# A change to a kernel

A Trainium2 kernel in raw Bass. Each change is traced through the code before it is run; then its result is given, and at the end why.

## The inputs

From the reference program:

~~~python
D_MODEL = 1024
BATCH = 1
SEQ = 1024
DEPTH = 2
N_MIXERS = 3
EPS = 1e-6
D_FF = 4 * D_MODEL
MLSTM_HEADS = 4
MLSTM_DV = D_MODEL // MLSTM_HEADS
MLSTM_DQK = MLSTM_DV // 2
MLSTM_CHUNK = 128
GATE_SOFTCAP = 15.0
MLSTM_QK = MLSTM_HEADS * MLSTM_DQK
MLSTM_IN = 2 * MLSTM_QK + 2 * D_MODEL + 2 * MLSTM_HEADS
DIFF_HEADS = 8
DIFF_DH = D_MODEL // (2 * DIFF_HEADS)
DIFF_DV = 2 * DIFF_DH
Q_BLOCK = 128
ROPE_THETA = 10000.0
SSD_INNER = 2 * D_MODEL
SSD_HEADDIM = 64
SSD_HEADS = SSD_INNER // SSD_HEADDIM
SSD_GROUPS = 8
SSD_STATE = 128
SSD_CONV = 4
SSD_CHUNK = 128
SSD_BC = SSD_GROUPS * SSD_STATE
SSD_CONV_DIM = SSD_INNER + 2 * SSD_BC
SSD_IN = SSD_INNER + SSD_CONV_DIM + SSD_HEADS
kernel_name = 'hybrid_mlstm_diffattn_ssd_trunk'
~~~

The reference program's inputs, by name, type and shape:

~~~text
x: float32 [1, 1024, 1024]
ln_mix: float32 [2, 1024]
ln_mlp: float32 [2, 1024]
w_up: float32 [2, 1024, 4096]
w_down: float32 [2, 4096, 1024]
ln_f: float32 [1024]
mlstm_w_in: float32 [1, 1024, 3080]
mlstm_b_gate: float32 [1, 8]
mlstm_norm: float32 [1, 1024]
mlstm_w_out: float32 [1, 1024, 1024]
diff_w_in: float32 [1, 1024, 3072]
diff_lam: float32 [1, 4, 64]
diff_norm: float32 [1, 128]
diff_w_out: float32 [1, 1024, 1024]
ssd_w_in: float32 [0, 1024, 6176]
ssd_conv_w: float32 [0, 4, 4096]
ssd_conv_b: float32 [0, 4096]
ssd_dt_bias: float32 [0, 32]
ssd_A_log: float32 [0, 32]
ssd_D: float32 [0, 32]
ssd_norm: float32 [0, 2048]
ssd_w_out: float32 [0, 2048, 1024]
~~~

## The kernel

This version passes the check below. Parts that the changes do not touch are left out, as marked.

~~~python
import math
import concourse.bass as bass
from concourse import mybir
from contextlib import ExitStack
import numpy as np
D = 1024
S = 1024
P = 128
NT = D // P
HALF = S // 2
NB = S // P
DFF = 4 * D
MH = 4
MV = D // MH
MQ = MV // 2
AH = 8
EPS = 1e-6
# ... lines 18 to 43 left out
        self.engine, self.sem, self.base, self.n = engine, sem, 0, 0
    def link(self, ins):
        ins.then_inc(self.sem, 1)
        self.n += 1
        self.engine.wait_ge(self.sem, self.base + self.n)
    def turn(self, start, index, per):
        self.base, self.n = start + index * per, 0
    def straight(self, start):
        self.base, self.n = start, 0
class Feed:
    def __init__(self, do, total):
        self.do, self.total, self.at = do, total, 0
    def __call__(self, n):
        end = min(self.at + n, self.total)
        self.do(self.at, end)
        self.at = end
def trunk(nc, x, ln_mix, ln_mlp, w_up, w_down, ln_f, m_w_in, m_b, m_norm, m_w_out,
# ... lines 61 to 64 left out
    G_GATE = 0
    G_MIX = [1, 1 + 24 + 8]
# ... lines 67 to 73 stand in the diff
    UNITS = 8
    STAGES = 7
# ... lines 76 to 93 left out
    B_LAYER = B_FIRST + 2 * 5 + 4 * B_UNIT
    def b_at(layer, unit, s, q):
        base = B_LAYER * layer
# ... lines 97 to 112 left out
    def norm_at(e, half=1):
        return e + 1 + (1 if e > 2 or (e == 2 and half == 1) else 0)
    B_LOADS = {}
    for slot in range(3):
# ... lines 117 to 120 left out
    for slot in range(3):
        seq = [(layer, s_) for layer in range(2) for s_ in range(STAGES) if s_ % 3 == slot]
        B_SAVES.update({key: 16 * (i + 1) for i, key in enumerate(seq)})
    hspill = nc.dram_tensor("hspill", [P, NT, S], f32, kind="Internal").ap()
    xs = nc.dram_tensor("xs", [STAGES, P, 2, 4, HALF], f32, kind="Internal").ap()
    with ExitStack() as ctx:
        def sem(name):
            return ctx.enter_context(nc.semaphore(name))
        def sb(name, shape, dt=f32, stack=ctx):
            return stack.enter_context(nc.sbuf_tensor(name, shape, dt))
        h = sb("h", [P, NT, S])
        rstd_bc = sb("rstd_bc", [P, 2, HALF])
        acc = sb("acc", [P, 2, HALF])
        with ExitStack() as s:
            a12d = sb("a12d", [P, 4, HALF], stack=s)
        relu = sb("relu", [P, 2, HALF])
        sq = sb("sq", [P, 2, HALF])
        ident = sb("ident", [P, P])
# ... lines 139 to 144 left out
        small = sb("small", [P, 12, NB])
        rstd = sb("rstd", [P, NB])
        cols = sb("cols", [P, 3, NB, MH])
# ... lines 148 to 163 left out
        a21, h11, lo_high = pair_of("a21", "h11", "one_lo1")
        h12, h21, hi_low = pair_of("h12", "h21", "one_hi0")
# ... lines 166 to 172 stand in the diff
            m_next = sb("m_next", [P, 4, S], stack=s)
            m_cur = sb("m_cur", [P, 4, S], stack=s)
            mo = sb("mo", [P, 2, S], stack=s)
            nm = sb("nm", [P, 2, HALF], stack=s)
            vt = sb("vt", [P, 2, MV + 1], stack=s)
            st = sb("st", [P, 2, MV + 1], stack=s)
            hn = sb("hn", [P, NB, MV + 1], stack=s)
# ... lines 180 to 183 left out
        with ExitStack() as s:
# ... lines 185 to 187 left out
            q_lo = sb("q_lo", [P, 2, S], f32r, stack=s)
            k_st = sb("k_st", [P, 2, S], f32r, stack=s)
            cosb = sb("cosb", [P, S], stack=s)
            sinb = sb("sinb", [P, S], stack=s)
# ... lines 192 to 197 stand in the diff
        A_HI = [a0_hi, w_hi[:, 1], w_hi[:, 0]]
        A_LO = [a0_lo, w_lo[:, 1], w_lo[:, 0]]
# ... lines 200 to 211 left out
        def flat(t):
            return t.rearrange("p a b -> p (a b)")
        sc, gate_in, rows = sq, relu, flat(acc[:, :, :])
        mv_cur, mk_cur, mq_cur = m_cur[:, 0:2], m_cur[:, 2], m_cur[:, 3]
        kw, em, pm, qs = (cb[:, 2 * j:2 * j + 2] for j in range(4))
# ... lines 217 to 224 left out
        ROW = [0, 2, 1, 3, 4]
        mgain = gains[:, 5 * NT:6 * NT]
# ... lines 227 to 230 left out
        aps = ctx.enter_context(nc.psum_tensor("aps", [P, 4, HALF], f32))
        mps = ctx.enter_context(nc.psum_tensor("mps", [P, 2, HALF], f32))
# ... lines 233 to 247 left out
        half_done = sem("half_done")
        evac = sem("evac")
        act_ready = sem("act_ready")
        emit_hi = sem("emit_hi")
        hid_ready = sem("hid_ready")
# ... lines 253 to 264 left out
        ysplit = sem("ysplit")
        xt_done, xt_copied, x_added = sem("xt_done"), sem("xt_copied"), sem("x_added")
# ... lines 267 to 272 stand in the diff
        gate_act, gate_dve = sem("gate_act"), sem("gate_dve")
        gt_done, gates_ready = sem("gt_done"), sem("gates_ready")
        sel_ready, rb_done, nm_ready, cur_ready = sem("sel_ready"), sem("rb_done"), sem("nm_ready"), sem("cur_ready")
        sig_ready = sem("sig_ready")
        a_done, v_ready, e_ready, p_ready = sem("a_done"), sem("v_ready"), sem("e_ready"), sem("p_ready")
        n_done, st_ready, num_out = sem("n_done"), sem("st_ready"), sem("num_out")
        hy_ready = sem("hy_ready")
        hy_done, y_out = sem("hy_done"), sem("y_out")
# ... lines 281 to 287 left out
        on_ready = sem("on_ready")
# ... lines 289 to 293 left out
        def _(sp):
            def load_panel(g, slot, src):
                if g is not None:
                    sp.wait_ge(w_split, g - 2)
                sp.dma_start(w_raw[:, slot], src).then_inc(w_ld[slot], 16)
            def tiles(w, col):
                return w[:, ds(col, P)].rearrange("(t p) n -> p t n", p=P)
# ... lines 301 to 338 left out
            def mixer_loads(layer):
                def six(i, first=False):
                    g = G_MIX[layer] + 6 * i
                    for p in range(6):
# ... lines 343 to 367 left out
                        if first and p == (1 if layer == 0 else 5):
                            sp.wait_ge(act_ready, 32 * layer + 16)
                            sp.dma_start(hspill, h[:, :, :]).then_inc(spilled, 16)
# ... lines 371 to 374 left out
                for p in range(2):
                    g = G_OUT[layer] + p
                    if layer == 1 and p == 1:
                        swap_halves(AH - 1, 0)
                    load_panel(g, g % 2, tiles(w, p * P))
                if layer == 1:
# ... lines 381 to 392 stand in the diff
            def up_block(layer, c, i, j):
# ... lines 394 to 398 left out
            def load_a(name, src):
                sp.dma_start(RAW[name][:, :, :], src).then_inc(raw_ld[name], 16)
            def save_b(layer, s):
                sp.wait_ge(b_ready, b_at(layer, 0, s, 1))
                sp.dma_start(xs[s], b_ring[s % 3][:, :, :, :].bitcast(f32)).then_inc(b_saved[s % 3], 16)
# ... lines 404 to 478 left out
        def _(pool):
# ... lines 480 to 495 left out
            def split(g, slot, use, first=False, piece=NT):
                pool.wait_ge(w_ld[slot], 16 * use)
                if not first:
                    pool.wait_ge(half_done, 2 * (g - 1))
                cuts = [slice(t, t + piece) for t in range(0, NT, piece)]
                for cut in cuts:
                    last = nc.gpsimd.tensor_tensor(w_hi[:, slot, cut], w_raw[:, slot, cut],
                                                   ones[:, :].unsqueeze(1).broadcast_to([P, piece, P]), ALU.mult)
                last.then_inc(pool_chain, 1)
                pool.wait_ge(pool_chain, 4 + g - elsewhere[0])
                for cut in cuts:
                    last = nc.gpsimd.tensor_tensor(w_lo[:, slot, cut], w_raw[:, slot, cut],
                                                   w_hi[:, slot, cut].bitcast(f32), ALU.subtract)
                last.then_inc(w_split, 1)
            split(1, 1, 1, first=True)
            for n in range(2, 2 * NT):
# ... lines 512 to 514 left out
                nc.gpsimd.tensor_tensor(acc[:, n % 2], acc[:, n % 2], sq[:, n % 2], ALU.add).then_inc(x_added, 1)
            split(2, 0, 1)
            def pairs(start, end):
# ... lines 518 to 529 stand in the diff
                        pool.wait_ge(oy_out, 2 * (t + 1))
                    cuts = [(half, slice(c, c + PIECE * P)) for half in range(2) for c in range(0, HALF, PIECE * P)]
# ... lines 532 to 546 stand in the diff
                pool.wait_ge(swapped[j], 64 * hd + 64)
                cuts = [slice(c, c + PIECE * P) for c in range(0, S, PIECE * P)]
# ... lines 549 to 563 left out
            def a_sums(layer, unit):
# ... lines 565 to 574 left out
                for q in range(2):
                    nc.gpsimd.tensor_tensor(half_of(a21, q), half_of(a11, q), half_of(a21, q),
                                            ALU.subtract).then_inc(a_added, 1)
                for q in range(2):
                    pool.wait_ge(a_ready, half_stage(layer, unit, s1_at, q))
                    nc.gpsimd.tensor_tensor(half_of(s_blk, q), half_of(s_blk, q), half_of(a11, q),
                                            ALU.subtract).then_inc(a_added, 1)
                pool.wait_ge(raw_ld[a12], loaded_at_own(layer, unit // 2))
                for q in range(2):
                    pool.wait_ge(a_ready, half_stage(layer, unit, s2_at, q))
                    nc.gpsimd.tensor_tensor(half_of(s_blk, q), half_of(RAW[a12], q), half_of(s_blk, q),
                                            ALU.subtract).then_inc(a_added, 1)
            def mlp(layer):
                for unit in range(2, UNITS):
                    a_sums(layer, unit)
# ... lines 590 to 599 stand in the diff
                    pool.wait_ge(w_split, G_MIX[1] + 2)
                    pool.wait_ge(cs_ld, 32)
                    with pool.Fori(0, AH // 2 - 1) as i:
                        for a in range(2):
                            attention_head(i, a)
                    attention_head(AH // 2 - 1, 0)
# ... lines 606 to 615 stand in the diff
                    rh, rl = piece(hi, k, half), piece(lo, k, half)
                    nc.tensor.matmul(dps[:, half], w_hi[:, slot, k], rh, start=(n == 0), stop=False)
                    nc.tensor.matmul(dps[:, half], w_lo[:, slot, k], rh, start=False, stop=False)
                    last = nc.tensor.matmul(dps[:, half], w_hi[:, slot, k], rl, start=False,
                                            stop=(n == NT - 1))
                    if n in hooks:
                        hooks[n]()
                last.then_inc(half_done, 1)
            def dense(x_in, g0, slot0, start, end):
                for u in range(start, end):
                    p, half, k = u // 16, (u // 8) % 2, u % 8
                    g, slot = g0 + p, (slot0 + p) % 2
# ... lines 628 to 675 left out
            def panels(g, slot0, n, hi, lo, ready=None, base=0, skip=0):
                for p in range(skip, n):
                    for half in range(2):
                        half_panel(g + p, (slot0 + p) % 2, half, hi, lo,
                                   ready if p == 0 else None, base)
            UP_OUT = ["x", "z", "z", "x", "x", "z", "x"]
            DOWN_OUT = ["x", "z", "x", "x", "z", "x", "z"]
# ... lines 683 to 744 left out
            def mlp(layer):
# ... lines 746 to 752 left out
                hooks = {(0, 0, 0): norm_hook}
                if layer == 0:
                    hooks[UNITS - 1, STAGES - 1, 0] = next_hook
                for unit in range(UNITS):
                    for s in range(STAGES):
                        for q in range(2):
                            half_product(layer, unit, s, q, hooks.get((unit, s, q)))
# ... lines 760 to 766 stand in the diff
                return nc.tensor.matmul(dps[:, half], w_hi[:, slot, k], rl, start=False, stop=(k == NT - 1))
            def early_tile(layer, s, half):
                for k in range(EARLY[layer]):
                    if EARLY_AT[layer][k] != s:
                        continue
                    if k == half == 0:
                        pe.wait_ge(w_split, G_OUT[layer])
# ... lines 774 to 789 stand in the diff
                    d, b = s, 2 * (s % 2)
                    if d >= 2:
# ... lines 792 to 797 left out
                if s == 0:
                    pe.wait_ge(gain_ld, 16 * 5)
                    n_rows = 6 * NT + 1
                    nc.tensor.transpose(mps[:, 1, 0:n_rows], gain_rows,
                                        ident[0:n_rows, 0:n_rows]).then_inc(gain_done, 1)
# ... lines 803 to 824 left out
            def broadcast_rows(hd):
                pe.wait_ge(sel_ready, hd + 1)
                for j in range(2):
                    for half in range(2):
# ... lines 829 to 837 stand in the diff
                        c, n, b = s, 8 * hd + s, s % 2
                        tok = slice(c * P, (c + 1) * P)
# ... lines 840 to 849 stand in the diff
                        early(s, 0)
                        c, n, b = s - 1, 8 * hd + s - 1, (s - 1) % 2
                        pe.wait_ge(p_ready, n + 1)
                        pe.wait_ge(v_ready, n + 1)
                        if c >= 1:
                            pe.wait_ge(st_ready, (NB - 1) * hd + c)
                        if c >= 2:
                            pe.wait_ge(num_out, n - 1)
                        last = nc.tensor.matmul(aps[:, 2 + b, 0:MV + 1], pm[:, b], vt[:, b], start=True, stop=(c == 0))
                        if c >= 1:
                            last = nc.tensor.matmul(aps[:, 2 + b, 0:MV + 1], qs[:, b], st[:, b], start=False, stop=True)
                        if c < NB - 1:
                            last = nc.tensor.matmul(mps[:, 0, 0:MV + 1], kw[:, b], vt[:, b], start=True, stop=True)
# ... lines 863 to 868 stand in the diff
                        last = nc.tensor.transpose(aps[:, 2 * j + c // 4, (c % 4) * P:(c % 4 + 1) * P],
                                                   hn[:, c, j * P:(j + 1) * P], ident[:, :])
                last.then_inc(hy_done, 1)
# ... lines 872 to 876 left out
            with pe.Fori(0, MH - 1) as hd:
                feed = Feed(lambda u, v: dense(one, G_MIX[0] + 6 * (hd + 1), G_MIX[0] % 2, u, v), 6 * 16)
                mlstm_core(hd, feed)
# ... lines 880 to 887 stand in the diff
                w = max(P * (m + 1), 2 * P)
                if m == 4 and not first:
                    pe.wait_ge(oy_out, 2 * hd)
                for c in range(2):
# ... lines 892 to 894 left out
                    for o in range(0, w, HALF):
                        e = max(min(w, o + HALF), o + 2 * P)
                        to = aps[:, 2 * c + o // HALF, 0:e - o]
# ... lines 898 to 1002 left out
        def _(act):
# ... lines 1004 to 1008 left out
            def emit(e, d, half, n, ready, value):
                cut = slice(half * HALF, (half + 1) * HALF)
                act.wait_ge(ready, value)
                if e == 0 and n >= 4:
                    act.wait_ge(x_added, n - 3)
                elif e > 0:
                    act.wait_ge(act_ready, n - 1)
                src = h[:, d, cut]
                last = nc.scalar.activation((acc if e == 0 and d == 0 else sq)[:, half], src, ACT.Square)
                if e == 0:
                    last = nc.scalar.activation(piece(one[0], d, half), src, ACT.Copy,
                                                scale=gain[:, ROW[e], d:d + 1])
                elif half == tokens(1):
                    last = nc.scalar.activation(b_ring[d // 4][:, 0, d % 4], src, ACT.Copy,
# ... lines 1023 to 1030 stand in the diff
                        act.wait_ge(oy_out, 2 * (AH - 1) + half + 1)
                    for t in range(EARLY[layer], NT):
                        cut = slice(half * HALF, (half + 1) * HALF)
                        nc.scalar.activation(piece(one[0], t, half), h[:, t, cut], ACT.Copy).then_inc(ysplit, 1)
# ... lines 1035 to 1042 stand in the diff
                unit, j = unit + j // 14, j % 14
                if unit == UNITS:
# ... lines 1045 to 1049 left out
                if name == "s":
                    which = {2: "s1", 3: "s2", 5: "s4"}[s] if up else {1: "s1", 2: "s2", 4: "s4"}[s]
                    act.wait_ge(a_added, added_at(layer, unit, which, q))
# ... lines 1053 to 1060 left out
                elif a >= 1:
                    act.wait_ge(half_done, 2 * (G_OUT[layer] + 6 + a))
                nc.scalar.activation(kt_view(A_HI[a % 3]), half_of(RAW[name], q), ACT.Copy).then_inc(a_hi, 1)
            def b_split(layer, unit, s, q):
                g = stage_of(unit, s)
                if g >= 3:
                    act.wait_ge(hs_done, half_stage(layer, 0, g - 3, 1))
                if 3 <= g < 3 + STAGES:
# ... lines 1069 to 1074 stand in the diff
                    if s == 5:
                        for n in range(2):
                            d = 4 + 2 * q + n
                            last = nc.scalar.activation(to[:, n], h_block(2, 2, q)[:, n], ACT.Copy,
                                                        scale=gain[:, ROW[2 * layer + 1], d:d + 1])
# ... lines 1080 to 1242 left out
            def mlstm_core(hd):
                g = G_MIX[0] + 6 * hd
                act.wait_ge(evac, 2 * (g + 6))
                nc.scalar.activation(mo[:, :, :], mo[:, :, :], ACT.Sigmoid).then_inc(sig_ready, 1)
                act.wait_ge(nm_ready, hd + 1)
                for s in range(NB + 1):
                    if s < NB:
                        c, n, b = s, 8 * hd + s, s % 2
                        act.wait_ge(a_done, n + 1)
                        if c >= 2:
                            act.wait_ge(n_done, n - 1)
                        if c < NB - 1:
                            nc.scalar.activation(kw[:, b], aps[:, b, 0:P], ACT.Copy, scale=cols[:, 2, c, ds(hd, 1)])
                        nc.scalar.activation(vt[:, b, 0:MV], aps[:, b, P:3 * P], ACT.Copy).then_inc(v_ready, 1)
                        if c >= 2:
                            act.wait_ge(p_ready, n - 1)
                        nc.scalar.activation(em[:, b], nm[:, c // 4, (c % 4) * P:(c % 4 + 1) * P], ACT.Exp,
                                             bias=cols[:, 0, c, ds(hd, 1)]).then_inc(e_ready, 1)
                    if s >= 1:
# ... lines 1262 to 1272 stand in the diff
            act.wait_ge(act_ready, 16 * 3)
            act.dma_start(cosb[:, :], cos_t).then_inc(cs_ld, 16)
# ... lines 1275 to 1277 left out
            def split_q(hd, c):
                if c == 0:
                    act.wait_ge(rot_ready, 2 * hd + 1)
                nc.scalar.activation(q_hi[MAP[c], c], a_next[MAP[c], 0], ACT.Copy).then_inc(qk_hi, 1)
            def split_k(hd):
                act.wait_ge(rot_ready, 2 * hd + 2)
                for c in range(2):
                    nc.scalar.activation(k_st[MAP[c], c], a_next[MAP[c], 1], ACT.Copy).then_inc(qk_hi, 1)
# ... lines 1286 to 1346 left out
            for n in range(NB):
                act.wait_ge(ft_done, 2 * n + 2)
                nc.scalar.activation(fout[:, n, HALF:D], out_bank(n, 1), ACT.Copy,
                                     scale=rstd[:, n:n + 1]).then_inc(f_out[1], 1)
        @block.vector
        def _(dve):
            ch = Chain(dve, dve_chain)
            def emit(e, d, half, n):
                cut = slice(half * HALF, (half + 1) * HALF)
                dve.wait_ge(emit_hi, n + 1)
                if e == 0:
                    nc.vector.scalar_tensor_tensor(piece(one[1], d, half), h[:, d, cut], gain[:, ROW[e], d:d + 1],
                                                   piece(one[0], d, half).bitcast(f32), ALU.mult,
                                                   ALU.subtract).then_inc(act_ready, 1)
                    return
                nc.vector.tensor_tensor(acc[:, half], acc[:, half], sq[:, half], ALU.add).then_inc(act_ready, 1)
                if half == tokens(1):
                    ring = b_ring[d // 4]
# ... lines 1365 to 1380 stand in the diff
                dve.wait_ge(ss_done, norm_at(e))
                v, t = scratch(sums[:, 0], 2 * NB)
                ch.link(nc.vector.tensor_scalar(v, sums[:, 0, 0:NB], 0.5 / D, 0.5 * EPS, ALU.mult, ALU.add))
                rsqrt_of_twice(v, rstd[:, :], t).then_inc(rstd_ready, 1)
# ... lines 1385 to 1388 left out
            def norm_half(e, half, sums):
                cut = slice(4 * half, 4 * half + 4)
# ... lines 1391 to 1393 left out
                rsqrt_of_twice(v, rstd[:, cut], t).then_inc(rstd_ready, 1)
            def copy_rstd(e, half):
                dve.wait_ge(bc_done, norm_at(e, half))
                ch.link(nc.vector.tensor_copy(rstd_bc[:, half], aps[:, half]))
            def take(g, half, dst, scale=1.0):
# ... lines 1399 to 1413 stand in the diff
                        dve.wait_ge(ysplit, 2 * LATE[0] * layer + n + 1)
                        nc.vector.tensor_tensor(piece(lo, t, half), h[:, t, cut],
# ... lines 1416 to 1425 stand in the diff
                    if d >= NT - 2:
                        a_rest(layer, 0, d - (NT - 2))
            def a_rest(layer, unit, j):
# ... lines 1429 to 1435 left out
                nc.vector.tensor_tensor(kt_view(A_LO[a % 3]), half_of(RAW[name], q),
                                        kt_view(A_HI[a % 3]).bitcast(f32), ALU.subtract).then_inc(a_ready, 1)
            def b_rest(layer, unit, s, q):
                ring = b_ring[stage_of(unit, s) % 3]
                hi, lo = tiles_of(ring[:, 0], q).bitcast(f32), tiles_of(ring[:, 1], q)
# ... lines 1441 to 1797 left out
            def mlstm_core(hd, feed):
# ... lines 1799 to 1843 left out
                for half in range(2):
                    for j in range(2):
                        cut = slice(half * HALF, (half + 1) * HALF)
                        nc.vector.scalar_tensor_tensor(h[:, ds(2 * hd + j, 1), cut].rearrange("p a b -> p (a b)"),
                                                       aps[:, 2 * j + half], mgain[:, ds(2 * hd + j, 1)],
                                                       mo[:, j, cut], ALU.mult, ALU.mult).then_inc(y_out, 1)
                dve.wait_ge(y_out, 4 * hd + 4)
            PER_HEAD = 5 + RSQRT_LINKS
            start = ch.base + ch.n
            with dve.Fori(0, MH - 1) as hd:
# ... lines 1854 to 1857 left out
                select_rows(hd + 1)
                feed(16)
# ... lines 1860 to 1867 stand in the diff
            ch.link(nc.vector.tensor_tensor(lamc[:, 2:3], lamc[:, 1:2], lamc[:, 0:1], ALU.subtract))
            ch.link(nc.vector.tensor_scalar(lamc[:, 0:1], lamc[:, 2:3], -LAM_INIT, None, ALU.add))
# ... lines 1870 to 1995 left out
~~~

## The check

Each version is built for the chip and then run in the instruction-level simulator with its race detector on. The run must end, and the outputs must be finite and agree with the reference within bounds. A version can fail by a data race, a semaphore race, a deadlock, NaN or inf, wrong values, a read of memory that it has not written, or a refusal by the build. The simulator fills memory that was never written with NaN and refuses most reads of bytes that still belong to an earlier tile.

## Change 1, to the kernel above

~~~diff
--- before.py
+++ after.py
@@ -67,7 +67,8 @@
     G_OUT = [g + 24 for g in G_MIX]
     LATE = [MV // P, 1]
     EARLY = [NT - n for n in LATE]
-    EARLY_AT = [[3, 4, 5, 6, 7, 8], [3, 4, 5, 6, 7, 8, 8]]
+    EARLY_AT = [[1, 2, 3, 4, 5, 6], [3, 4, 5, 6, 7, 8, 8]]
+    IN_RING = [2, 0]
     HID_OUT = [0, 2 * LATE[0]]
     def tokens(role):
         return 2 - role
@@ -166,7 +167,7 @@
         h22, a22d, lo_low = pair_of("h22", "a22d", "one_lo0")
         one = ((hi_low, hi_high), (lo_low, lo_high))
         def piece(t, d, half):
-            return t[d // 4][:, half, d % 4]
+            return t(d, half) if callable(t) else t[d // 4][:, half, d % 4]
         with ExitStack() as s:
             x_tok = sb("x_tok", [P, NB, D], stack=s)
         with ExitStack() as s:
@@ -192,6 +193,12 @@
             ee = sb("ee", [P, 2, S], stack=s)
             at = sb("at", [P, NB, P], stack=s)
         b_ring = [sb(f"b_ring{j}", [P, 2, 4, HALF], f32r) for j in range(3)]
+        def y_parts(layer):
+            def part(which):
+                def at(d, half):
+                    return b_ring[2][:, which, 2 * d + half] if d < IN_RING[layer] else piece(one[which], d, half)
+                return at
+            return part(0), part(1)
         a11 = sb("a11", [P, 4, HALF])
         a0_hi = sb("a0_hi", [P, NT, P], f32r)
         a0_lo = sb("a0_lo", [P, NT, P], f32r)
@@ -267,6 +274,7 @@
         ss_done = sem("ss_done")
         rstd_ready, bc_done = sem("rstd_ready"), sem("bc_done")
         spilled = sem("spilled")
+        first_reloaded = sem("first_reloaded")
         reloaded = [sem("early_reloaded"), sem("late_reloaded")]
         dve_chain, act_chain, pool_chain = sem("dve_chain"), sem("act_chain"), sem("pool_chain")
         lam_sums, lam_exp = sem("lam_sums"), sem("lam_exp")
@@ -381,12 +389,16 @@
                     swap_halves(AH - 1, 1)
                     repeat_q(AH - 1)
                 for t in range(NT):
+                    if layer == 0 and t in (2, 6):
+                        p = 2 + t // 6
+                        load_panel(G_OUT[0] + p, (G_OUT[0] + p) % 2, tiles(w, p * P))
                     if t < EARLY[layer]:
                         sp.wait_ge(y_early, EARLY[0] * layer + t + 1)
                     else:
                         sp.wait_ge(hid_ready, HID_OUT[layer] + LATE[layer] + t - EARLY[layer] + 1)
-                    sp.dma_start(h[:, t], hspill[:, t]).then_inc(reloaded[t >= EARLY[layer]], 16)
-                with sp.Fori(1, 4) as i:
+                    done = first_reloaded if t < IN_RING[layer] else reloaded[t >= EARLY[layer]]
+                    sp.dma_start(h[:, t], hspill[:, t]).then_inc(done, 16)
+                with sp.Fori(2 if layer == 0 else 1, 4) as i:
                     for p in range(2):
                         load_panel(G_OUT[layer] + 2 * i + p, (G_OUT[layer] + p) % 2,
                                    tiles(w, i * (2 * P) + p * P))
@@ -518,12 +530,13 @@
                 with pool.Fori(0, (end - start) // 2) as i:
                     split(start + 2 * i, 1, i + (start + 1) // 2)
                     split(start + 1 + 2 * i, 0, i + (start + 1) // 2)
-            def split_early(layer):
-                hi, lo = one
-                pool.wait_ge(half_done, 2 * G_OUT[layer])
-                if layer == 1:
-                    pool.wait_ge(on_ready, AH - 1)
-                for t in range(EARLY[layer]):
+            def split_early(layer, start, end):
+                hi, lo = y_parts(layer)
+                if start == IN_RING[layer]:
+                    pool.wait_ge(half_done, 2 * G_OUT[layer])
+                    if layer == 1:
+                        pool.wait_ge(on_ready, AH - 1)
+                for t in range(start, end):
                     if layer == 0:
                         pool.wait_ge(y_out, 4 * (t * P // MV + 1))
                     else:
@@ -532,15 +545,15 @@
                     for half, cut in cuts:
                         y = h[:, t, half * HALF + cut.start:half * HALF + cut.stop]
                         last = nc.gpsimd.tensor_tensor(
-                            hi[t // 4][:, half, t % 4, cut].rearrange("p (b c) -> p b c", c=P),
+                            piece(hi, t, half)[:, cut].rearrange("p (b c) -> p b c", c=P),
                             y.rearrange("p (b c) -> p b c", c=P),
                             ones[:, :].unsqueeze(1).broadcast_to([P, PIECE, P]), ALU.mult)
                     last.then_inc(y_early_hi, 1)
                     pool.wait_ge(y_early_hi, EARLY[0] * layer + t + 1)
                     for half, cut in cuts:
                         y = h[:, t, half * HALF + cut.start:half * HALF + cut.stop]
-                        last = nc.gpsimd.tensor_tensor(lo[t // 4][:, half, t % 4, cut], y,
-                                                       hi[t // 4][:, half, t % 4, cut].bitcast(f32), ALU.subtract)
+                        last = nc.gpsimd.tensor_tensor(piece(lo, t, half)[:, cut], y,
+                                                       piece(hi, t, half)[:, cut].bitcast(f32), ALU.subtract)
                     last.then_inc(y_early, 1)
             def rotate(hd, j):
                 x, partner = a_next[:, j], swap[:, j]
@@ -590,10 +603,17 @@
             pairs(3, G_OUT[0])
             for layer in range(2):
                 g = G_OUT[layer]
+                split_early(layer, 0, IN_RING[layer])
                 split(g, 1, (g + 1) // 2)
-                split_early(layer)
+                split_early(layer, IN_RING[layer], EARLY[layer])
                 split(g + 1, 0, (g + 1) // 2)
-                pairs(g + 2, g + 8)
+                if layer == 0:
+                    pool.wait_ge(half_done, 2 * (g + 1) + 1)
+                    split(g + 2, 1, (g + 3) // 2)
+                    split(g + 3, 0, (g + 3) // 2)
+                    pairs(g + 4, g + 8)
+                else:
+                    pairs(g + 2, g + 8)
                 mlp(layer)
                 if layer == 0:
                     elsewhere[0] = 3
@@ -606,10 +626,10 @@
                     attention_head(AH // 2 - 1, 1, more=False)
         @block.tensor
         def _(pe):
-            def half_panel(g, slot, half, hi, lo, ready=None, base=0, hooks={}, order=range(NT)):
+            def half_panel(g, slot, half, hi, lo, ready=None, base=0, hooks={}, order=range(NT), taken=None):
                 if half == 0:
                     pe.wait_ge(w_split, g)
-                pe.wait_ge(evac, 2 * g + half - 1)
+                pe.wait_ge(evac, 2 * g + half - 1 if taken is None else taken)
                 for n, k in enumerate(order):
                     if ready is not None:
                         pe.wait_ge(ready, base + emitted(k, half) + 1)
@@ -760,7 +780,7 @@
                         if unit == s == 0:
                             broadcast_rstd(e, mps)
             def out_tile(layer, half, k):
-                g, slot, (hi, lo) = G_OUT[layer], G_OUT[layer] % 2, one
+                g, slot, (hi, lo) = G_OUT[layer], G_OUT[layer] % 2, y_parts(layer)
                 rh, rl = piece(hi, k, half), piece(lo, k, half)
                 nc.tensor.matmul(dps[:, half], w_hi[:, slot, k], rh, start=(k == 0), stop=False)
                 nc.tensor.matmul(dps[:, half], w_lo[:, slot, k], rh, start=False, stop=False)
@@ -774,16 +794,24 @@
                         pe.wait_ge(evac, 2 * G_OUT[layer])
                     pe.wait_ge(y_early, EARLY[0] * layer + k + 1)
                     out_tile(layer, half, k)
-            def out_product(layer):
+            def late_tiles(layer, half):
+                for k in range(EARLY[layer], NT):
+                    pe.wait_ge(hid_ready, HID_OUT[layer] + LATE[layer] * half + k - EARLY[layer] + 1)
+                    last = out_tile(layer, half, k)
+                last.then_inc(half_done, 1)
+            def out_product(layer, between=None):
                 g = G_OUT[layer]
-                for half in range(2):
-                    for k in range(EARLY[layer], NT):
-                        pe.wait_ge(hid_ready, HID_OUT[layer] + LATE[layer] * half + k - EARLY[layer] + 1)
-                        last = out_tile(layer, half, k)
-                    last.then_inc(half_done, 1)
-                panels(g, g % 2, 2, *one, skip=1)
+                y = y_parts(layer)
+                late_tiles(layer, 0)
+                if between is None:
+                    late_tiles(layer, 1)
+                    panels(g, g % 2, 2, *y, skip=1)
+                else:
+                    half_panel(g + 1, (g + 1) % 2, 0, *y, hooks={3: between})
+                    late_tiles(layer, 1)
+                    half_panel(g + 1, (g + 1) % 2, 1, *y, taken=2 * g + 3)
                 with pe.Fori(1, 4) as i:
-                    panels(g + 2 * i, g % 2, 2, *one)
+                    panels(g + 2 * i, g % 2, 2, *y)
             pe.wait_ge(const_ok, 4)
             for s in range(NT + 2):
                 if s < NT:
@@ -829,9 +857,8 @@
                         last = nc.tensor.matmul(aps[:, 2 * j + half], sel[:, j], rows_hl[:, half * HALF:(half + 1) * HALF],
                                                 start=True, stop=True)
                 last.then_inc(rb_done, 1)
-            def mlstm_core(hd, feed, early=lambda s, half: None):
-                feed(12)
-                pe.wait_ge(cur_ready, hd + 1)
+            def mlstm_chunks(hd, inputs, feed, early=lambda s, half: None):
+                keys, vals, queries = inputs
                 pe.wait_ge(nm_ready, hd + 1)
                 for s in range(NB + 1):
                     if s < NB:
@@ -840,10 +867,10 @@
                         if c >= 2:
                             pe.wait_ge(p_ready, n - 1)
                             pe.wait_ge(v_ready, n - 1)
-                        nc.tensor.transpose(aps[:, b, 0:P], mk_cur[:, tok], ident[:, :])
+                        nc.tensor.transpose(aps[:, b, 0:P], keys[:, tok], ident[:, :])
                         for j in range(2):
-                            nc.tensor.transpose(aps[:, b, (1 + j) * P:(2 + j) * P], mv_cur[:, j, tok], ident[:, :])
-                        nc.tensor.matmul(aps[:, b, 3 * P:4 * P], mk_cur[:, tok], mq_cur[:, tok],
+                            nc.tensor.transpose(aps[:, b, (1 + j) * P:(2 + j) * P], vals[:, j, tok], ident[:, :])
+                        nc.tensor.matmul(aps[:, b, 3 * P:4 * P], keys[:, tok], queries[:, tok],
                                          start=True, stop=True).then_inc(a_done, 1)
                         feed(3)
                     if s >= 1:
@@ -863,6 +890,10 @@
                         last.then_inc(n_done, 1)
                         feed(2 if s < NB else 20)
                         early(s, 1)
+            def mlstm_core(hd, feed):
+                feed(12)
+                pe.wait_ge(cur_ready, hd + 1)
+                mlstm_chunks(hd, (mk_cur, mv_cur, mq_cur), feed)
                 for j in range(2):
                     pe.wait_ge(hy_ready, 2 * hd + j + 1)
                     for c in range(NB):
@@ -880,8 +911,22 @@
                 feed(16)
                 broadcast_rows(hd + 1)
                 feed(6 * 16)
-            mlstm_core(MH - 1, lambda n: None, lambda s, half: early_tile(0, s, half))
-            out_product(0)
+            def last_y(half, j, to):
+                n = 2 * half + j + 1
+                pe.wait_ge(hy_ready, 2 * (MH - 1) + n)
+                for c in range(4):
+                    last = nc.tensor.transpose(to[:, c * P:(c + 1) * P], hn[:, 4 * half + c, j * P:(j + 1) * P], ident[:, :])
+                last.then_inc(hy_done, 1)
+            def last_second_half():
+                last_y(1, 0, aps[:, 1])
+                pe.wait_ge(num_out, 8 * MH)
+                last_y(1, 1, aps[:, 2])
+            pe.wait_ge(evac, 2 * (G_MIX[0] + 6 * (MH - 1) + 4))
+            mlstm_chunks(MH - 1, (m_next[:, 2], m_next[:, 0:2], m_next[:, 3]), lambda n: None,
+                         lambda s, half: early_tile(0, s, half))
+            last_y(0, 0, mps[:, 1])
+            last_y(0, 1, aps[:, 0])
+            out_product(0, last_second_half)
             mlp(0)
             def scores(hd, m, first=False):
                 n = 8 * hd + m
@@ -1023,8 +1068,10 @@
                                                 scale=gain[:, ROW[e], d:d + 1])
                 last.then_inc(emit_hi, 1)
             ch = Chain(act, act_chain)
-            def split_y(layer):
+            def split_y(layer, between=None):
                 for half in range(2):
+                    if half == 1 and between is not None:
+                        between()
                     if layer == 0:
                         act.wait_ge(y_out, 4 * (MH - 1) + 2 * (half + 1))
                     else:
@@ -1035,8 +1082,10 @@
             def emissions(e, g):
                 for d in range(NT):
                     for half in range(2):
-                        emit(e, d, half, 16 * e + 2 * d + half,
-                             evac, 2 * (g + d) + half + 1)
+                        added = 2 * (g + d) + half + 1
+                        if e == 1 and (d, half) == (0, 1):
+                            added += 1
+                        emit(e, d, half, 16 * e + 2 * d + half, evac, added)
                     if d >= NT - 2:
                         a_split(e // 2, 0, d - (NT - 2))
             def a_split(layer, unit, j):
@@ -1069,6 +1118,8 @@
                     act.wait_ge(b_saved[g % 3], B_SAVES[layer, g - 3])
                 to = tiles_of(b_ring[g % 3][:, 0], q)
                 if unit == 0:
+                    if s == 2 and IN_RING[layer]:
+                        act.wait_ge(half_done, 2 * (G_OUT[layer] + NT))
                     t = {2: 0, 3: 1, 4: 2, 6: 3}.get(s)
                     if t is not None:
                         act.wait_ge(t_ready, t_at(layer, 0, t, q))
@@ -1262,11 +1313,45 @@
                         c, n, b = s - 1, 8 * hd + s - 1, (s - 1) % 2
                         act.wait_ge(n_done, n + 1)
                         nc.scalar.activation(hn[:, c], aps[:, 2 + b, 0:MV + 1], ACT.Copy)
-                        nc.scalar.activation(mps[:, 1, b * MV:(b + 1) * MV], aps[:, 2 + b, 0:MV], ACT.Square,
+                        nc.scalar.activation(flat(relu[:, :, :])[:, b * MV:(b + 1) * MV], aps[:, 2 + b, 0:MV], ACT.Square,
                                              scale=(0.5 / MV) ** 0.5, accum_out=small[:, 3, c:c + 1]).then_inc(num_out, 1)
-            with act.Fori(0, MH) as hd:
+            def mlstm_last():
+                hd = MH - 1
+                g = G_MIX[0] + 6 * hd
+                act.wait_ge(evac, 2 * (g + 5) + 1)
+                nc.scalar.activation(mo[:, 0], mo[:, 0], ACT.Sigmoid)
+                nc.scalar.activation(mo[:, 1, 0:HALF], mo[:, 1, 0:HALF], ACT.Sigmoid).then_inc(sig_ready, 1)
+                act.wait_ge(nm_ready, hd + 1)
+                def decay(c):
+                    nc.scalar.activation(em[:, c % 2], nm[:, c // 4, (c % 4) * P:(c % 4 + 1) * P], ACT.Exp,
+                                         bias=cols[:, 0, c, hd:hd + 1]).then_inc(e_ready, 1)
+                decay(0)
+                for s in range(NB + 1):
+                    if s < NB:
+                        c, n, b = s, 8 * hd + s, s % 2
+                        act.wait_ge(a_done, n + 1)
+                        if c >= 2:
+                            act.wait_ge(n_done, n - 1)
+                        if c < NB - 1:
+                            nc.scalar.activation(kw[:, b], aps[:, b, 0:P], ACT.Copy, scale=cols[:, 2, c, hd:hd + 1])
+                        nc.scalar.activation(vt[:, b, 0:MV], aps[:, b, P:3 * P], ACT.Copy).then_inc(v_ready, 1)
+                        if c < NB - 1:
+                            if c >= 1:
+                                act.wait_ge(p_ready, n)
+                            decay(c + 1)
+                    if s >= 1:
+                        c, n, b = s - 1, 8 * hd + s - 1, (s - 1) % 2
+                        act.wait_ge(n_done, n + 1)
+                        nc.scalar.activation(hn[:, c], aps[:, 2 + b, 0:MV + 1], ACT.Copy)
+                        nc.scalar.activation(flat(relu[:, :, :])[:, b * MV:(b + 1) * MV], aps[:, 2 + b, 0:MV], ACT.Square,
+                                             scale=(0.5 / MV) ** 0.5, accum_out=small[:, 3, c:c + 1]).then_inc(num_out, 1)
+            def last_sigmoid():
+                act.wait_ge(evac, 2 * G_OUT[0])
+                nc.scalar.activation(mo[:, 1, HALF:S], mo[:, 1, HALF:S], ACT.Sigmoid).then_inc(sig_ready, 1)
+            with act.Fori(0, MH - 1) as hd:
                 mlstm_core(hd)
-            split_y(0)
+            mlstm_last()
+            split_y(0, between=last_sigmoid)
             emissions(1, G_OUT[0])
             mlp(0)
             act.wait_ge(hs_done, half_stage(0, UNITS - 1, 6, 1))
@@ -1365,16 +1450,18 @@
                     nc.vector.scalar_tensor_tensor(ring[:, 1, d % 4], h[:, d, cut], gain[:, ROW[e], d:d + 1],
                                                    ring[:, 0, d % 4].bitcast(f32), ALU.mult,
                                                    ALU.subtract).then_inc(b_ready, 1)
-            def rsqrt_of_twice(v, y, t):
+            def rsqrt_seed(v, y):
                 ch.link(nc.vector.tensor_scalar(y.bitcast(i32), v.bitcast(i32), -0.5,
                                                 float(0x5F3759DF - 0x400000 - 0x80000000), ALU.mult, ALU.add))
-                for step in range(3):
-                    ch.link(nc.vector.tensor_tensor(t, v, y, ALU.mult))
-                    ch.link(nc.vector.tensor_tensor(t, t, y, ALU.mult))
-                    last = nc.vector.scalar_tensor_tensor(y, t, -1.5, y, ALU.add, ALU.mult)
-                    if step < 2:
-                        ch.link(last)
-                return last
+            def rsqrt_step(v, y, t):
+                ch.link(nc.vector.tensor_tensor(t, v, y, ALU.mult))
+                ch.link(nc.vector.tensor_tensor(t, t, y, ALU.mult))
+                return nc.vector.scalar_tensor_tensor(y, t, -1.5, y, ALU.add, ALU.mult)
+            def rsqrt_of_twice(v, y, t):
+                rsqrt_seed(v, y)
+                ch.link(rsqrt_step(v, y, t))
+                ch.link(rsqrt_step(v, y, t))
+                return rsqrt_step(v, y, t)
             def scratch(bank, start, size=NB):
                 return [bank[:, start + 2 * j * NB:start + 2 * j * NB + size] for j in range(2)]
             def norm(e, sums=mps):
@@ -1399,15 +1486,15 @@
                 dve.wait_ge(half_done, 2 * g + half + 1)
                 nc.vector.scalar_tensor_tensor(dst, dps[:, half], scale, rstd_bc[:, half], ALU.mult,
                                                ALU.mult).then_inc(evac, 1)
-            def add_h(g, d, half):
+            def add_h(g, d, half, done=None):
                 cut = slice(half * HALF, (half + 1) * HALF)
-                dve.wait_ge(half_done, 2 * g + half + 1)
+                dve.wait_ge(half_done, 2 * g + half + 1 if done is None else done)
                 nc.vector.tensor_tensor(h[:, d, cut], h[:, d, cut], dps[:, half:half + 1] if
                                         isinstance(d, bass.DynSlice) else dps[:, half],
                                         ALU.add).then_inc(evac, 1)
-            def split_y(layer):
+            def split_y(layer, halves=(0, 1)):
                 hi, lo = one
-                for half in range(2):
+                for half in halves:
                     for t in range(EARLY[layer], NT):
                         n = LATE[layer] * half + t - EARLY[layer]
                         cut = slice(half * HALF, (half + 1) * HALF)
@@ -1416,10 +1503,21 @@
                                                 piece(hi, t, half).bitcast(f32),
                                                 ALU.subtract).then_inc(hid_ready, 1)
             def out_product(layer):
-                nc.vector.memset(acc[:, :, :], 0.0)
-                for d in range(NT):
+                g, e = G_OUT[layer], 2 * layer + 1
+                if layer == 0:
+                    add_h(g + 1, 1, 0, done=2 * g + 2)
+                    emit(e, 0, 0, 16 * e)
+                    add_h(g, 0, 1, done=2 * g + 3)
+                    emit(e, 0, 1, 16 * e + 1)
+                    emit(e, 1, 0, 16 * e + 2)
+                    add_h(g + 1, 1, 1)
+                    emit(e, 1, 1, 16 * e + 3)
+                else:
+                    nc.vector.memset(acc[:, :, :], 0.0)
+                for d in range(2 if layer == 0 else 0, NT):
                     late = d >= EARLY[layer]
-                    dve.wait_ge(reloaded[late], 16 * sum((LATE if late else EARLY)[:layer + 1]))
+                    done = sum(LATE[:layer + 1]) if late else sum(EARLY[:layer + 1]) - sum(IN_RING[:layer + 1])
+                    dve.wait_ge(reloaded[late], 16 * done)
                     for half in range(2):
                         add_h(G_OUT[layer] + d, d, half)
                         emit(2 * layer + 1, d, half, 16 * (2 * layer + 1) + 2 * d + half)
@@ -1860,8 +1958,84 @@
                 take_rows(hd + 1)
                 feed(6 * 16)
             ch.straight(start + PER_HEAD * (MH - 1))
-            mlstm_core(MH - 1, lambda n: None)
-            split_y(0)
+            def root_parts(half):
+                cut = slice(4 * half, 4 * half + 4)
+                v, t = scratch(mps[:, 0], MV + 8 + 64 * half, 4)
+                return v, small[:, 10, cut], t
+            def root_start(half):
+                cut = slice(4 * half, 4 * half + 4)
+                v, y, t = root_parts(half)
+                den, hd = hn[:, cut, MV], MH - 1
+                dve.wait_ge(num_out, 8 * hd + 4 * half + 4)
+                ch.link(nc.vector.tensor_copy(v, den))
+                ch.link(nc.vector.tensor_tensor(v, v, den, ALU.mult))
+                ch.link(nc.vector.tensor_tensor(v, v, cols[:, 1, cut, hd], ALU.max))
+                ch.link(nc.vector.scalar_tensor_tensor(v, v, 0.5 * EPS, small[:, 3, cut], ALU.mult, ALU.add))
+                rsqrt_seed(v, y)
+            def scale_last(half, j):
+                cut = slice(4 * half, 4 * half + 4)
+                part = hn[:, cut, j * P:(j + 1) * P]
+                nc.vector.tensor_tensor(part, part, small[:, 10, cut].unsqueeze(2).broadcast_to([P, 4, P]),
+                                        ALU.mult).then_inc(hy_ready, 1)
+            def take_last(half, j, src):
+                cut, d = slice(half * HALF, (half + 1) * HALF), 2 * (MH - 1) + j
+                dve.wait_ge(hy_done, MH - 1 + 2 * half + j + 1)
+                dve.wait_ge(sig_ready, MH + (1 if (half, j) == (1, 1) else 0))
+                nc.vector.scalar_tensor_tensor(h[:, d, cut], src, mgain[:, d:d + 1], mo[:, j, cut],
+                                               ALU.mult, ALU.mult).then_inc(y_out, 1)
+            def mlstm_last():
+                hd = MH - 1
+                queries = m_next[:, 3]
+                dve.wait_ge(evac, 2 * (G_MIX[0] + 6 * hd + 4))
+                dve.wait_ge(nm_ready, hd + 1)
+                nc.vector.memset(acc[:, :, :], 0.0)
+                for s in range(NB):
+                    c, n, b = s, 8 * hd + s, s % 2
+                    scc = sc[:, c // 4, (c % 4) * P:(c % 4 + 1) * P]
+                    if c >= 2:
+                        dve.wait_ge(n_done, n - 1)
+                    if c >= 1:
+                        nc.vector.tensor_tensor(qs[:, b], queries[:, c * P:(c + 1) * P], scc, ALU.mult)
+                    dve.wait_ge(e_ready, n + 1)
+                    dve.wait_ge(a_done, n + 1)
+                    nc.vector.tensor_tensor(pm[:, b], em[:, b], aps[:, b, 3 * P:4 * P], ALU.mult).then_inc(p_ready, 1)
+                    if s == 7:
+                        scale_last(0, 0)
+                    if s >= 1:
+                        c, n, b = s - 1, 8 * hd + s - 1, (s - 1) % 2
+                        dve.wait_ge(n_done, n + 1)
+                        if c == 0:
+                            nc.vector.tensor_copy(st[:, 1], mps[:, 0, 0:MV + 1]).then_inc(st_ready, 1)
+                        else:
+                            dve.wait_ge(st_ready, (NB - 1) * hd + c)
+                            nc.vector.scalar_tensor_tensor(st[:, 1 - b], st[:, b],
+                                                           sc[:, c // 4, (c % 4 + 1) * P - 1:(c % 4 + 1) * P],
+                                                           mps[:, 0, 0:MV + 1], ALU.mult,
+                                                           ALU.add).then_inc(st_ready, 1)
+                    if s == 5:
+                        root_start(0)
+                        ch.link(rsqrt_step(*root_parts(0)))
+                    elif s == 6:
+                        ch.link(rsqrt_step(*root_parts(0)))
+                        ch.link(rsqrt_step(*root_parts(0)))
+                    elif s == 7:
+                        scale_last(0, 1)
+                dve.wait_ge(spilled, 16)
+                take_last(0, 0, mps[:, 1])
+                take_last(0, 1, aps[:, 0])
+                root_start(1)
+                split_y(0, (0,))
+                for step in range(3):
+                    ch.link(rsqrt_step(*root_parts(1)))
+                dve.wait_ge(first_reloaded, 16 * IN_RING[0])
+                add_h(G_OUT[0], 0, 0)
+                scale_last(1, 0)
+                scale_last(1, 1)
+                take_last(1, 0, aps[:, 1])
+                take_last(1, 1, aps[:, 2])
+                dve.wait_ge(y_out, 4 * MH)
+                split_y(0, (1,))
+            mlstm_last()
             out_product(0)
             mlp(0)
             dve.wait_ge(lam_exp, 1)
~~~

### Trace

1. The hunks in order.
 - Constants: `EARLY_AT[0]` becomes [1..6]; `IN_RING = [2, 0]`. `piece` accepts a callable; `y_parts` puts layer 0 tiles 0 and 1 in `b_ring[2][:, which, 0..3]`.
 - SP: new semaphore `first_reloaded`; panels G_OUT[0]+2 and +3 load at t=2 and t=6, and the loop then starts at 2.
 - Pool: `split_early` in two pieces; an extra `half_done` wait and two peeled splits.
 - PE: `half_panel(taken=)`, `late_tiles`, reordered `out_product`, `mlstm_chunks` on `m_next`, `last_y`.
 - ACT: Square scratch moves from mps bank 1 to `relu`; `mlstm_last`, `last_sigmoid`; the emission count is shifted; `b_split` gains a wait.
 - DVE: rsqrt is split up; `mlstm_last` uses scratch in `mps[:, 0]`; `out_product` reordered.

2. Does the ring hold the tiles safely? G_MIX = [1, 33], so G_OUT = [25, 57]. Index 2*d+half runs 0..3 inside the 4 of `b_ring`. Pool writes hi and lo before `y_early`, and PE waits `y_early` k+1. The next printed writer is `b_split` at unit 0, s=2, which now waits `half_done` 2*(25+8)=66, the end of the product. Emissions use `b_ring[d // 4]`, rings 0 and 1. Other aliases of the ring are in left-out lines. Closed on the printed code.

3. Panel splits with g=25. PE order is (25,0), (26,0), (25,1), (26,1), giving `half_done` 51, 52, 53, 54. Split 27 overwrites slot 1, held by panel 25 until 53; its own wait is 52, and the new line `pool.wait_ge(half_done, 2 * (g + 1) + 1)` is 53. Split 28 waits 54. Uses: split(27) 14, split(28) 14, `pairs(29, 33)` starts at (30)//2=15. SP waits `w_split` 25 for panel 27, which Pool gives before tiles 2..5, and 26 for panel 28, given before t=6 is needed. Closed.

4. Evacuation with g=25. DVE adds in the order (25,0), (26,0), (25,1), (26,1): evac 51..54. PE (26,0) waits 2*26-1=51. PE (26,1) has `taken=2 * g + 3`=53, the drain of dps bank 1. Panel 27 waits 53 and 54. ACT emission (0,1) waits 52+1=53, (1,0) waits 53, (1,1) waits 54. Each matches.

5. Reloads. `first_reloaded` gets 2 x 16 and DVE waits 32. The early semaphore gets 4 tiles: 16*(6-2)=64; for layer 1, 16*(13-2)=176. The reload of h[0] waits `y_early` 1, after Pool's lo read. Closed.

6. Layer 1 on Pool: `split_early(1, 0, 0)` waits `half_done` 114 and `on_ready` 7 before split(57). Panel 56 does not need split 57, and PE's early tile already waited for `y_early`, which lay behind those same waits. No cycle.

7. Tail of the last head. `hy_ready` is 6 after three heads, then 7..10; `last_y` waits 6+n. `hy_done` is 3, then 4..7; `take_last` waits 3+2*half+j+1. `sig_ready` gives 4 and 5. `y_out` keeps its half-major order, so ACT's 14 and 16 hold. DVE adds (25,0) before scaling the second half; PE panel (26,0) waits for that add, and its hook waits for the scaling. No deadlock. aps bank 0 is free by v/p of chunk 6, bank 1 by chunk 7, bank 2 by `num_out` 32.

8. Does `decay(c + 1)` overwrite `em` too early? Slot (c+1)%2 was last read for chunk c-1, and `act.wait_ge(p_ready, n)` counts that read. Closed. Moving it removed something, however: `e_ready` used to be incremented after kw and vt had been copied from `aps[:, b]`, so DVE's `pm` read of `aps[:, b, 3 * P:4 * P]` came after ACT's reads of that bank. Now `e_ready` n+1 is given one chunk earlier. At chunk 1, ACT and DVE are both released by `a_done` and read bank 1 with no order between them. The Trainium skill (PSUM) states that any two engines in one bank and quadrant at once collide, two reads included.

9. The rsqrt scratch. `root_parts(0)` gives v at mps[:, 0, 264:268] and t at 280:284, in the same 2 KiB bank as the state product `mps[:, 0, 0:MV + 1]`, columns 0..256. The bytes are disjoint, so no element is overwritten; `start=True` clears bits only. Operands are legal: each DVE instruction has at most one PSUM tensor input.
 What orders PE against these DVE accesses? At s=5 DVE issues `p_ready` for chunk 5, then the st update for chunk 4 with `st_ready` 7*hd+5, then `root_start(0)`, whose `num_out` wait covers only chunks 0..3.
 PE's chunk 5 waits `p_ready`, `v_ready`, `st_ready` 7*hd+5 and `num_out` of chunk 3. All can be met before or during `root_start`. It then issues `nc.tensor.matmul(mps[:, 0, 0:MV + 1], kw[:, b], vt[:, b], ...)`. Meanwhile DVE runs four linked operations, the seed and a step on the same bank.
 No later DVE increment is waited for by that matmul, and DVE waits for `n_done` of chunk 5 only at s=6, after the first step. So a PE write and DVE reads and writes of mps bank 0 are unordered on all partitions.

10. The same happens at s=6: the chunk 5 update gives `st_ready` 7*hd+6, PE may issue chunk 6's state product, and DVE runs two more steps on bank 0. Chunk 7 has no state product (c < NB-1), and `root_start(1)` comes after all of them. The rest of the printed core keeps engines in separate banks: aps by b and 2+b, dps by half.

11. `relu` as Square scratch: gate_in is the same buffer, and its last reader is in left-out lines. ACT writes columns 0..511 only. Not decidable; it carries little weight. That `m_next` equals `m_cur` without scaling also rests on left-out lines.

12. Weighing. Counts, slots, reloads and the new PE order all agree. What stays open is PSUM sharing: mps bank 0 between PE's state products for chunks 5 and 6 and DVE's rsqrt, and aps bank b between ACT and DVE. The first is unordered on every schedule and close in time, because the same `st_ready` releases PE just as DVE starts. The forecast is a PSUM bank conflict reported as a race; the doubt is that the bytes are disjoint, so a detector working by bytes alone would let it pass.

Verdict before the run: it fails with a data race (chance of passing: 46 in 100).

### Result

The version failed with a data race.

~~~text
RaceCondition: Single-core race (core 0)
READ(mo) without proper synchronization with prior op WRITE(b_ring2) which is Pool instruction #76, but this READ is only synchronized with Pool instructions through #73.
Prior Instruction I-806 :  PL TensorTensor wait:S[y_out]>=4 out=[dt.float32r@b_ring2_set:[[4096, 128], [1, 256]]] in=[dt.float32@h_set:[[8192, 128], [1, 256]], dt.float32@ones_set:[[128, 128], [0, 2], [1, 128]]] op=AluOpType.mult 
Current Instruction I-13716 : DVE TensorScalarPtr out=[dt.float32@h_set:R[DVE_tmp_13714][[8192, 128], [1, 512]]] in=[dt.float32@aps_set:[[2048, 128], [1, 512]], dt.float32@gains_set:R[DVE_tmp_13721][[49, 128], [1, 1]], dt.float32@mo_set:[[2048, 128], [1, 512]]] op0=AluOpType.mult reverse0=False op1=AluOpType.mult reverse1=False apply_transpose=False is_tensor_scalar_addr=False is_scalar_tensor_tensor=True is_tensor_tensor_scan=False negate_second_output=False  update:S[y_out]++1
~~~

## Trying a fix

The Pool write is the hi half of tile 0: `split_early(0, 0, 2)` now runs before the `half_done` wait, and `pool.wait_ge(y_out, 4 * (t * P // MV + 1))` asks for 4, the end of head 0. The DVE read of `mo`, with register-held `h` and gain offsets, is in the looped `mlstm_core`. `m_next` and `m_cur` take 16 KiB each, so after the closed stack `b_ring[0]` likely lies on `m_next`, `b_ring[1]` on `m_cur`, and `b_ring[2]` on `mo`, `nm`, `vt` and most of `st`, which even the last head needs. Step 2 had left these aliases open. Only `m_cur` is idle there, since `mlstm_last` reads `m_next`. Moving the tiles to index 1 would meet emissions d >= 4. The repair can exchange the places of rings 1 and 2, and wait until head 2 has left `m_cur`: `y_out` 12.

~~~diff
--- before.py
+++ after.py
@@ -193,5 +193,6 @@
             ee = sb("ee", [P, 2, S], stack=s)
             at = sb("at", [P, NB, P], stack=s)
-        b_ring = [sb(f"b_ring{j}", [P, 2, 4, HALF], f32r) for j in range(3)]
+        b_ring = [sb(f"b_ring{j}", [P, 2, 4, HALF], f32r) for j in (0, 2, 1)]
+        b_ring[1], b_ring[2] = b_ring[2], b_ring[1]
         def y_parts(layer):
             def part(which):
@@ -539,5 +540,5 @@
                 for t in range(start, end):
                     if layer == 0:
-                        pool.wait_ge(y_out, 4 * (t * P // MV + 1))
+                        pool.wait_ge(y_out, 4 * max(MH - 1, t * P // MV + 1))
                     else:
                         pool.wait_ge(oy_out, 2 * (t + 1))
~~~

Ring 2 now lies on `m_cur`, whose head 2 readers precede `y_out` 12; that count needs no panel past 24, so Pool cannot deadlock on it. Ring 1 lies on `mo` and its neighbours, first written by emission d = 4, behind `take_last`. The space total is unchanged. Risks are left-out aliases in the attention phase, and a hidden fault in the PSUM scratch or `relu`. Passing is somewhat likelier than not. Chance of passing: 62 in 100.

The patched version failed with a data race.

~~~text
PsumBankConflict: PSUM bank conflict (core 0): Activation READ(aps) and the earlier DVE READ(aps) both use PSUM bank 2, partitions 0-31, and nothing orders them: the earlier instruction is DVE instruction #314 and engine Activation is only synchronized with DVE instructions through #311. Two engines may not access one 2048-byte PSUM bank within the same 32-partition quadrant at the same time, reads included and whether or not their bytes overlap (here partitions 0-127 on DVE and 0-127 on Activation): the bank is one single-ported RAM per partition and the hardware does not arbitrate. On trn2 the NEFF runs to completion and NRT reports TRAINIUM_NC_ERROR_TYPE_PSUM_COLLISION (NRT_EXEC_COMPLETED_WITH_ERR, code 1004), a colliding read can return corrupted data and a colliding Activation or DVE write is mostly dropped; measured for every pairing of a PE write, an Activation read or write and a DVE read or write in one block, clean across quadrants and across banks. Order the two with a semaphore wait, or put them on different banks. (neuron-cc's scheduler fences such pairs, in a pass conco
~~~

### A second try, on top of the first

The first fault is gone, and one that it hid now shows. The message, cut at its end, has an Activation read of `aps` after a DVE read in PSUM bank 2, likely `aps[:, 0]`. This is step 8's finding, and chunk 0 already meets it: `decay(0)` gives `e_ready` before `a_done`; then `a_done` 25 releases both DVE's `pm` read and ACT's `kw` and `vt` reads of the same bank. The old core gave `e_ready` after `vt`. DVE must wait for this chunk's `v_ready`; moving `decay` back would undo the change. The same slip stands in `root_parts`: its scratch shares `mps[:, 0]` with the state products of chunks 5 and 6, as steps 9 and 10 found. Columns 512 and up of `relu`, untouched by the Square, can hold it in SBUF.

~~~diff
--- before.py
+++ after.py
@@ -1962,5 +1962,5 @@
             def root_parts(half):
                 cut = slice(4 * half, 4 * half + 4)
-                v, t = scratch(mps[:, 0], MV + 8 + 64 * half, 4)
+                v, t = scratch(relu[:, 1], 64 * half, 4)
                 return v, small[:, 10, cut], t
             def root_start(half):
@@ -2000,4 +2000,5 @@
                     dve.wait_ge(e_ready, n + 1)
                     dve.wait_ge(a_done, n + 1)
+                    dve.wait_ge(v_ready, n + 1)
                     nc.vector.tensor_tensor(pm[:, b], em[:, b], aps[:, b, 3 * P:4 * P], ALU.mult).then_inc(p_ready, 1)
                     if s == 7:
~~~

ACT raises `v_ready` n+1 without needing `p_ready` n+1, so the wait closes no cycle, and it puts both ACT reads before `pm`. With the scratch in SBUF, the last head's state products share bank 0 only with its `st` updates, which `n_done` and `st_ready` order. The risks are a left-out use of the upper half of `relu`, and another fault still hidden later in the run. No count changes, so passing is more likely. Chance of passing: 69 in 100.

The patched version passed the check.

The run passed with the three faults patched together; the `mps` and `relu` hunk was not tested alone, and nothing ran on a chip. The patch cures them and keeps the design. `y_out` 12 also awaits head 2's gating, past its printed `m_cur` reads, so it is later than those reads need. Moving `decay` back would have undone only that part of the change, not the whole of it. "Step 2 had left these aliases open" is false: it ended "Closed on the printed code". The ring placement and the free half of `relu` rested partly on left-out lines.

## Why change 1 failed

Buffers of a closed stack share bytes with what is allocated next, so an early write must come after the last use of those bytes in every trip, and in the peeled last head where it uses them. Before, `split_early` wrote to `one`, behind the `half_done` wait; with `start` 0 and `IN_RING[0]` 2 that wait is skipped. The `half_done` wait alone would not do, since `take_last` reads `mo` afterwards. A chip would be harmed: the skill's overview calls unsynchronised concurrent access to one memory a real hazard. In PSUM two engines must be ordered wherever they use one bank in one 32-partition quadrant, whether or not their bytes overlap.

The trace in hindsight. The forecast of a data race was right, but its PSUM conflict was not the first to be reported: the first race is in SBUF. Step 2 is the false step: "Other aliases of the ring are in left-out lines. Closed on the printed code." The printed sizes and the closed stack leave the third ring on `mo`. Step 12 repeats it: "What stays open is PSUM sharing". The last sentence of step 10 is false too: "The rest of the printed core keeps engines in separate banks". ACT's `kw` and `vt` reads and DVE's `pm` read share `aps[:, b]`, as step 8 had found. Step 8 holds and was borne out by the second run, though chunk 0 already has the fault that it places at chunk 1. The check goes by bank and quadrant and counts two reads, which answers step 12's doubt about disjoint bytes. The conflict of steps 9 and 10 holds by the printed code, but no message showed it; the patched version removes it. Step 11 rests on left-out lines.

To carry over. When a change writes a buffer earlier than before, find which closed-stack buffers share its bytes by adding up sizes in allocation order, and check that the writer waits for their last reads and writes in every remaining loop trip and in the code peeled off after the loop. When it moves a semaphore increment, look for what the old place also ordered, PSUM banks included.
